# Expert weight streaming: loading some weight parts in smaller pieces, with per-piece arrival waits and an earlier release of half a slot

A Trainium2 kernel in raw Bass, reviewed for correctness before it was run.

## The reference

~~~python
import jax, jax.numpy as jnp
from jax import lax
import numpy as np
D_MODEL = 1024
BATCH = 1
SEQ = 512
DEPTH = 1
HEAD_DIM = 64
A_Q_HEADS = 8
A_KV_HEADS = 2
A_GROUP = A_Q_HEADS // A_KV_HEADS
B_GROUPS = ((128, 1), (512, 4), (2048, 16))
B_HEADS_PER_GROUP = 4
B_HEADS = B_HEADS_PER_GROUP * len(B_GROUPS)
GRID_W = 64
ROPE_THETA = 10000.0
Q_BLOCK = 128
N_EXPERTS = 16
EXPERT_FF = 1024
EC_CAPACITY_FACTOR = 2
NORM_EPS = 1e-6
NEG_INF = -1e30
A_Q_W = A_Q_HEADS * HEAD_DIM
A_KV_W = A_KV_HEADS * HEAD_DIM
B_W = B_HEADS * HEAD_DIM
B_OUT_W = B_HEADS_PER_GROUP * HEAD_DIM
N_IN = A_Q_W + 2 * A_KV_W + 3 * B_W + 2 * D_MODEL
kernel_name = "hybrid_gqa2drope_dilated_alibi_ecmoe"
def rms_norm(x, g):
    xf = x.astype(jnp.float32)
    y = xf * lax.rsqrt(jnp.mean(xf * xf, axis=-1, keepdims=True) + NORM_EPS)
    return (y * g.astype(jnp.float32)).astype(x.dtype)
def axial_rope_tables(seq):
    rows = seq // GRID_W
    row_id = jnp.repeat(jnp.arange(rows, dtype=jnp.float32), GRID_W)
    col_id = jnp.tile(jnp.arange(GRID_W, dtype=jnp.float32), rows)
    half = HEAD_DIM // 2
    inv_freq = 1.0 / (ROPE_THETA ** (jnp.arange(0, half, 2, dtype=jnp.float32) / half))
    ang_r = row_id[:, None] * inv_freq[None, :]
    ang_c = col_id[:, None] * inv_freq[None, :]
    return (jnp.cos(ang_r)[:, None, :], jnp.sin(ang_r)[:, None, :],
            jnp.cos(ang_c)[:, None, :], jnp.sin(ang_c)[:, None, :])
def _rotate(x, cos, sin):
    n = x.shape[-1] // 2
    x1, x2 = x[..., :n], x[..., n:]
    return jnp.concatenate([x1 * cos - x2 * sin, x2 * cos + x1 * sin], axis=-1)
def apply_axial_rope(x, tables):
    cos_r, sin_r, cos_c, sin_c = tables
    xf = x.astype(jnp.float32)
    half = HEAD_DIM // 2
    out = jnp.concatenate([_rotate(xf[..., :half], cos_r, sin_r),
                           _rotate(xf[..., half:], cos_c, sin_c)], axis=-1)
    return out.astype(x.dtype)
def axial_gqa_attention(q, k, v, q_g, k_g):
    bsz, seq, _ = q.shape
    q = rms_norm(q.reshape(bsz, seq, A_Q_HEADS, HEAD_DIM), q_g)
    k = rms_norm(k.reshape(bsz, seq, A_KV_HEADS, HEAD_DIM), k_g)
    v = v.reshape(bsz, seq, A_KV_HEADS, HEAD_DIM)
    tables = axial_rope_tables(seq)
    q = apply_axial_rope(q, tables) * (HEAD_DIM ** -0.5)
    k = apply_axial_rope(k, tables)
    q = q.reshape(bsz, seq, A_KV_HEADS, A_GROUP, HEAD_DIM)
    def block(s0):
        qb = lax.dynamic_slice_in_dim(q, s0, Q_BLOCK, axis=1)
        s = jnp.einsum('bqkgd,bskd->bkgqs', qb, k).astype(jnp.float32)
        p = jax.nn.softmax(s, axis=-1).astype(v.dtype)
        return jnp.einsum('bkgqs,bskd->bqkgd', p, v)
    starts = jnp.arange(seq // Q_BLOCK, dtype=jnp.int32) * Q_BLOCK
    o = lax.map(block, starts)
    return jnp.moveaxis(o, 0, 1).reshape(bsz, seq, A_Q_W)
def dilated_window_attention(q, k, v):
    bsz, seq, _ = q.shape
    n_g = len(B_GROUPS)
    q = q.reshape(bsz, seq, n_g, B_HEADS_PER_GROUP, HEAD_DIM) * (HEAD_DIM ** -0.5)
    k = k.reshape(bsz, seq, n_g, B_HEADS_PER_GROUP, HEAD_DIM)
    v = v.reshape(bsz, seq, n_g, B_HEADS_PER_GROUP, HEAD_DIM)
    qs = [q[:, :, gi] for gi in range(n_g)]
    ks = [k[:, :, gi] for gi in range(n_g)]
    vs = [v[:, :, gi] for gi in range(n_g)]
    slopes = jnp.exp2(-8.0 * jnp.arange(1, B_HEADS + 1, dtype=jnp.float32) / B_HEADS)
    slopes = slopes.reshape(n_g, B_HEADS_PER_GROUP)
    def block(s0):
        t = s0 + jnp.arange(Q_BLOCK, dtype=jnp.int32)
        outs, lses = [], []
        for gi, (window, dil) in enumerate(B_GROUPS):
            n_side = window // (2 * dil)
            off = np.arange(-n_side, n_side + 1, dtype=np.int32) * dil
            idx = t[:, None] + jnp.asarray(off)[None, :]
            valid = (idx >= 0) & (idx < seq)
            idxc = jnp.clip(idx, 0, seq - 1)
            qb = lax.dynamic_slice_in_dim(qs[gi], s0, Q_BLOCK, axis=1)
            kg = ks[gi][:, idxc]
            vg = vs[gi][:, idxc]
            s = jnp.einsum('bqhd,bqkhd->bhqk', qb, kg).astype(jnp.float32)
            s = s - slopes[gi][:, None, None] * jnp.abs(jnp.asarray(off, jnp.float32))[None, None, :]
            s = jnp.where(valid[None, None], s, NEG_INF)
            lse = jax.nn.logsumexp(s, axis=-1)
            p = jnp.exp(s - lse[..., None]).astype(vg.dtype)
            outs.append(jnp.einsum('bhqk,bqkhd->bqhd', p, vg))
            lses.append(lse)
        w = jax.nn.softmax(jnp.stack(lses, axis=0), axis=0)
        w = jnp.swapaxes(w, 2, 3)[..., None]
        o = jnp.sum(jnp.stack(outs, axis=0).astype(jnp.float32) * w, axis=0)
        return o.astype(v.dtype)
    starts = jnp.arange(seq // Q_BLOCK, dtype=jnp.int32) * Q_BLOCK
    o = lax.map(block, starts)
    return jnp.moveaxis(o, 0, 1).reshape(bsz, seq, B_OUT_W)
def expert_choice_swiglu(h, w_router, w_gate, w_up, w_down):
    bsz, seq, dm = h.shape
    cap = EC_CAPACITY_FACTOR * seq // N_EXPERTS
    aff = jax.nn.softmax(jnp.einsum('bsd,de->bse', h, w_router).astype(jnp.float32), axis=-1)
    g, idx = lax.top_k(jnp.swapaxes(aff, 1, 2), cap)
    xin = jax.vmap(lambda hb, ib: hb[ib])(h, idx)
    a = jnp.einsum('becd,edf->becf', xin, w_gate)
    u = jnp.einsum('becd,edf->becf', xin, w_up)
    y = jnp.einsum('becf,efd->becd', jax.nn.silu(a) * u, w_down) * g[..., None].astype(h.dtype)
    return jax.vmap(lambda ib, yb: jnp.zeros((seq, dm), yb.dtype).at[ib.reshape(-1)].add(yb.reshape(-1, dm)))(idx, y)
def setup_inputs(seed: int = 0) -> dict:
    key = jax.random.key(seed)
    ks = jax.random.split(key, 16)
    f32 = jnp.float32
    nrm = lambda k, shape, fan_in: jax.random.normal(k, shape, f32) * (fan_in ** -0.5)
    gain = lambda k, shape: 1.0 + 0.02 * jax.random.normal(k, shape, f32)
    return {
        "x": jax.random.normal(ks[0], (BATCH, SEQ, D_MODEL), f32),
        "norm1_g": gain(ks[1], (DEPTH, D_MODEL)),
        "w_in": nrm(ks[2], (DEPTH, D_MODEL, N_IN), D_MODEL),
        "b_gates": 0.1 * jax.random.normal(ks[3], (DEPTH, 2 * D_MODEL), f32),
        "q_norm_g": gain(ks[4], (DEPTH, HEAD_DIM)),
        "k_norm_g": gain(ks[5], (DEPTH, HEAD_DIM)),
        "w_o_a": nrm(ks[6], (DEPTH, A_Q_W, D_MODEL), A_Q_W),
        "w_o_b": nrm(ks[7], (DEPTH, B_OUT_W, D_MODEL), B_OUT_W),
        "w_out": nrm(ks[8], (DEPTH, D_MODEL, D_MODEL), D_MODEL),
        "norm2_g": gain(ks[9], (DEPTH, D_MODEL)),
        "w_router": nrm(ks[10], (DEPTH, D_MODEL, N_EXPERTS), D_MODEL),
        "w_gate": nrm(ks[11], (DEPTH, N_EXPERTS, D_MODEL, EXPERT_FF), D_MODEL),
        "w_up": nrm(ks[12], (DEPTH, N_EXPERTS, D_MODEL, EXPERT_FF), D_MODEL),
        "w_down": nrm(ks[13], (DEPTH, N_EXPERTS, EXPERT_FF, D_MODEL), EXPERT_FF),
        "normf_g": gain(ks[14], (D_MODEL,)),
    }
def reference(x, norm1_g, w_in, b_gates, q_norm_g, k_norm_g, w_o_a, w_o_b, w_out,
              norm2_g, w_router, w_gate, w_up, w_down, normf_g):
    splits = np.cumsum([A_Q_W, A_KV_W, A_KV_W, B_W, B_W, B_W, D_MODEL])
    for l in range(DEPTH):
        h = rms_norm(x, norm1_g[l])
        z = jnp.einsum('bsd,dn->bsn', h, w_in[l])
        qa, ka, va, qb, kb, vb, ga, gb = jnp.split(z, splits, axis=-1)
        gate_a = jax.nn.sigmoid(ga + b_gates[l, :D_MODEL])
        gate_b = jax.nn.sigmoid(gb + b_gates[l, D_MODEL:])
        ya = jnp.einsum('bsc,cd->bsd', axial_gqa_attention(qa, ka, va, q_norm_g[l], k_norm_g[l]), w_o_a[l])
        yb = jnp.einsum('bsc,cd->bsd', dilated_window_attention(qb, kb, vb), w_o_b[l])
        x = x + jnp.einsum('bsc,cd->bsd', gate_a * ya + gate_b * yb, w_out[l])
        x = x + expert_choice_swiglu(rms_norm(x, norm2_g[l]), w_router[l], w_gate[l], w_up[l], w_down[l])
    return rms_norm(x, normf_g)
_drawn_inputs = setup_inputs
def setup_inputs(seed=0):
    import zlib
    import numpy as np
    out = dict(_drawn_inputs(seed))
    spreads = {}
    factors = {'norm1_g': 7.175,
     'b_gates': 7.675,
     'q_norm_g': 8.0,
     'k_norm_g': 8.0,
     'norm2_g': 3.278,
     'normf_g': 2.876}
    for name, (base, spread) in spreads.items():
        noise = np.random.default_rng([zlib.crc32(name.encode()), seed]).standard_normal(out[name].shape)
        drawn = base * np.exp(spread * noise) if base else spread * noise
        out[name] = __import__('jax').numpy.asarray(drawn.astype(out[name].dtype))
    for name, factor in factors.items():
        out[name] = (out[name] * factor).astype(out[name].dtype)
    return out
~~~

## The kernel before

This version passed the check below.

Parts that the change does not touch are left out, as marked.

~~~python
import math
from contextlib import ExitStack
import numpy as np
import concourse.bass as bass
from concourse import mybir
ALU = mybir.AluOpType
ACT = mybir.ActivationFunctionType
F32 = mybir.dt.float32
F32R = mybir.dt.float32r
AX = mybir.AxisListType.X
P = 128
SEQ = 512
D = 1024
NT = SEQ // P
KC = D // P
HD = 64
A_HEADS, A_KV = 8, 2
B_GROUPS = ((128, 1), (512, 4), (2048, 16))
NG = len(B_GROUPS)
B_HPG = 4
B_HEADS = NG * B_HPG
A_Q_W, A_KV_W, B_W = A_HEADS * HD, A_KV * HD, B_HEADS * HD
NE = 16
FF = 1024
CAP = 2 * SEQ // NE
EPS = 1e-6
GRID_W = 64
ROPE_THETA = 10000.0
FAR = 1e32
HUGE = 3e38
KIB = 1024
COL_A = 0
COL_BQ = A_Q_W + 2 * A_KV_W
COL_BK = COL_BQ + B_W
COL_BV = COL_BK + B_W
COL_GA = COL_BV + B_W
COL_GB = COL_GA + D
RING = 4
SLOTS = 16
FIRST_PARTED, LAST_PARTED = range(8, 14), range(92, 96)
ONCE = (16, 7)
HALF_OUT = D // P // 2
SCALE = HD ** -0.5
SLOPES = [2.0 ** (-8.0 * (i + 1) / B_HEADS) for i in range(B_HEADS)]
def strips_in_order():
    out = [("a", i) for i in range((A_Q_W + 2 * A_KV_W) // P)]
    out += [("v", i) for i in (4, 5, 0, 1, 2, 3)]
    for hp in range(B_HPG // 2):
        out += [(kind, g, hp) for kind in "qk" for g in range(NG)]
    for j in range(KC):
        out += [("ga", j), ("gb", j), ("wo", j)]
    return out + [("out", i) for i in range(D // P)]
def encoder_block(nc, x, norm1_g, w_in, b_gates, q_norm_g, k_norm_g, w_o_a, w_o_b, w_out, norm2_g,
                  w_router, w_gate, w_up, w_down, normf_g, identity, rope, distance, slots, out):
    strips = strips_in_order()
    at = {s: n for n, s in enumerate(strips)}
    w_in_k = w_in[0].rearrange("(k p) n -> p k n", p=P)
    w_oa_k = w_o_a[0].rearrange("(k p) n -> p k n", p=P)
    w_ob_k = w_o_b[0].rearrange("(k p) n -> p k n", p=P)
    w_out_k = w_out[0].rearrange("(k p) n -> p k n", p=P)
    x_t = x[0].rearrange("(i c) d -> i c d", c=NT)
    out_t = out[0].rearrange("(i c) d -> i c d", c=NT)
    OA, OB = A_Q_W // P, B_HPG * HD // P
    base = (nc.sbuf_base + 31) // 32 * 32
    def sb(name, shape, kib, dt=F32):
        return nc.alloc_sbuf_tensor_at(name, [P] + shape, dt, offset=base + int(kib * KIB))
    hT_hi = sb("hT_hi", [KC, SEQ], 0, F32R)
    hT_lo = sb("hT_lo", [KC, SEQ], 16, F32R)
    w_raw = sb("w_raw", [RING, KC, P], 32)
    w_hi = sb("w_hi", [RING, KC, P], 48, F32R)
    w_lo = sb("w_lo", [RING, KC, P], 64, F32R)
    first_hi = sb("first_hi", [2, KC, P], 80, F32R)
# ... lines 73 to 112 left out
    LANES = 32 + NE
# ... lines 114 to 134 left out
    HALF = KC // 2
    PART = HALF // 2
    wide_slot = [sb(f"wslot{i}", [HALF * D], kib) for i, kib in
                 enumerate((W0 + 32, 0, 16, W0 + 48, 32, 64, W0 + 64, W0 + 80))]
    wslot = [wide[:, PART * D * i:PART * D * (i + 1)].rearrange("p (k n) -> p k n", n=D)
             for wide in wide_slot for i in range(2)]
    wslot += [sb(f"wslot_once{i}", [PART, D], 48 + 8 * i) for i in range(2)]
    xn_hi = sb("xn_hi", [NT, D], W0, F32R)
    xn_lo = sb("xn_lo", [NT, D], W0 + 16, F32R)
# ... lines 144 to 171 left out
    with ExitStack() as ctx:
        def sem(name):
            return ctx.enter_context(nc.semaphore(name))
        psum = ctx.enter_context(nc.psum_tensor("psum", [P, 8, 512], F32))
# ... lines 176 to 202 left out
        hT_lo_done = sem("hT_lo_done")
        proj_done = sem("proj_done")
        proj_read_act = sem("proj_read_act")
        proj_read_dve = sem("proj_read_dve")
        dve_step = sem("dve_step")
        first_gates_open = sem("first_gates_open")
        a_sumsq = sem("a_sumsq")
        a_ms = sem("a_ms")
        a_rstd = sem("a_rstd")
        a_parts = sem("a_parts")
        a_turned = sem("a_turned")
        a_turned_read = sem("a_turned_read")
        score_done = sem("score_done")
        nmax_done = sem("nmax_done")
        exp_done = sem("exp_done")
        probs_normed = sem("probs_normed")
        probs_turned = sem("probs_turned")
        pT_done = sem("pT_done")
        pv_done = sem("pv_done")
        o_hi_done = sem("o_hi_done")
        o_lo_done = sem("o_lo_done")
        col_hi_done = sem("col_hi_done")
        branch_done = sem("branch_done")
        gates_used = sem("gates_used")
        merged = sem("merged")
        silu_half = sem("silu_half")
        m_hi_done = sem("m_hi_done")
        m_lo_done = sem("m_lo_done")
        w_slot_in = [sem(f"w_slot_in{i}") for i in range(SLOTS + len(ONCE))]
        w_slot_used = [sem(f"w_slot_used{i}") for i in range(SLOTS + len(ONCE))]
        router_in = sem("router_in")
        gf_in = sem("gf_in")
        ones_row_set = sem("ones_row_set")
        gf_spread = sem("gf_spread")
        gf_done = sem("gf_done")
        sumsq2 = sem("sumsq2")
        ssq2_summed = sem("ssq2_summed")
        rstd2 = sem("rstd2")
        xn_hi_done = sem("xn_hi_done")
        xn_lo_done = sem("xn_lo_done")
        x2_turned = sem("x2_turned")
        h2T_act_done = sem("h2T_act_done")
        h2T_dve_done = sem("h2T_dve_done")
        w_rt_scaled = sem("w_rt_scaled")
        four_sum_set = sem("four_sum_set")
        w_rt_gap_set = sem("w_rt_gap_set")
        four_parts_done = sem("four_parts_done")
        four_parts_read = sem("four_parts_read")
        logits_done = sem("logits_done")
        route_turned = sem("route_turned")
        smax_done = sem("smax_done")
        sexp_done = sem("sexp_done")
        aff_done = sem("aff_done")
        aff_hi_done = sem("aff_hi_done")
        aff_lo_done = sem("aff_lo_done")
        eight_taken = sem("eight_taken")
        least_done = sem("least_done")
        masks_set = sem("masks_set")
        later_done = sem("later_done")
        within_done = sem("within_done")
        xn_copied = sem("xn_copied")
# ... lines 264 to 302 left out
        NA = A_HEADS * NT
        RES0 = g_at[("res", 0, 0)]
        N_COL = 2 * NG * 2
        N_TOK = 4 * NT
        def raw_home(n):
            kind, i = strips[n][0:2]
            if n < 14:
                return RING + i % 2 if (kind, i) in (("a", 0), ("a", 1), ("v", 4), ("v", 5)) or n >= 12 else \
                    i - 2 if kind == "a" else i
            return n % RING
        def before_in_home(n, homes=raw_home):
            return max((m for m in range(n) if homes(m) == homes(n)), default=None)
        def part_home(n):
            return ("out", n) if strips[n][0] == "out" and strips[n][1] < HALF_OUT else raw_home(n)
        def probs_of(u):
            return (probs_a if u < NA else probs_b)[u % 3]
        def wait_probs_free(eng, u):
            before = u - 3 if u < NA else max(u - 3, NA - 1)
            if before >= 0:
                eng.wait_ge(probs_turned, before + 1)
        def column(of, u):
            return of[:, u % 4:u % 4 + 1]
        def res_part(p, c):
            if p < 2 and (p, c) != (1, NT - 1):
                return HALF_OUT * p, HALF_OUT
            return HALF_OUT + 2 * (p - 1), 2
        def tile_summed(eng, c, p=None):
            if p is None:
                p = 2 if c == NT - 1 else 1
            eng.wait_ge(proj_read_dve, N_COL + g_at[("res", p, c)] - RES0 + 1)
        HALVES = [(w, h, e) for e in range(2) for h in range(2) for w in (w_gate, w_up)]
        HALVES += [(w_down, h, e) for e in range(2) for h in range(2)]
        PAIRS = NE // 2
        def part_at(p, matrix, h, e, k):
            return 2 * (len(HALVES) * p + HALVES.index((matrix, h, e))) + k // PART
        def parted(half):
            return half < SLOTS // 2 or half in FIRST_PARTED or half in LAST_PARTED
        def place_of(m):
            if m in ONCE:
                return SLOTS + ONCE.index(m)
            if m in (1, 2):
                return 3 - m
            return (m - sum(n < m for n in ONCE)) % SLOTS
        N_PARTS = 2 * len(HALVES) * PAIRS
        tenants = [[m for m in range(N_PARTS) if place_of(m) == i] for i in range(SLOTS + len(ONCE))]
        def turn_of(m):
            return tenants[place_of(m)].index(m)
        def wait_part_used(eng, m):
            eng.wait_ge(w_slot_used[place_of(m)], turn_of(m) + 1)
        def wait_place_free(eng, m):
            if turn_of(m):
                eng.wait_ge(w_slot_used[place_of(m)], turn_of(m))
        def wait_part_in(eng, m):
            if m % 2 and not parted(m // 2):
                return
            own = [n for n in tenants[place_of(m)] if n <= m and (n % 2 == 0 or parted(n // 2))]
            eng.wait_ge(w_slot_in[place_of(m)], 16 * len(own))
        col_groups = [g for g in groups if g[0] == "col"]
        N_COL_A = 2 * NG + 1
        A_LEAD = 3
        A_FILL = [min(N_COL_A * KC, A_LEAD + 2 + (i + 1) * (N_COL_A * KC - A_LEAD - 2) // (NA - 2)) for i in range(NA)]
        B_FILL = ([2, 3, 4, 5, 6, 8, 8, 8], [3, 6, 8, 8, 11, 14, 16, 16])
        def filled_at(plan, g):
            return next(i for i, steps in enumerate(plan) if steps >= KC * (g + 1))
        def q_of(hp, hh, g):
            if hp and g == 0:
                return qB_next[:, hh, :]
            if hp and g == 1:
                return (oT_hi, oT_lo)[hh][:, OA + 1, :]
            return qB[:, g, hh, :]
        SUM_BANKS = {0: 0, 1: 2, 3: 6, 2: 4}
        SUM_TILES = list(SUM_BANKS)
        LAST_PIECES = [(c, f) for c in SUM_TILES for f in range(2)]
        OUT_PIECES = [(0, 0), (0, 1), (3, 0), (1, 0), (3, 1), (1, 1), (2, 0), (2, 1)]
        def sum_of(c, f):
            return bank[SUM_BANKS[c] + f]
        def wait_sum(eng, c, f):
            eng.wait_ge(scattered, 8 * (PAIRS - 1) + LAST_PIECES.index((c, f)) + 1)
        LOW_BY_POOL = [(3, 0), (2, 1), (3, 1)]
        def added_bank(c, f):
            return 4 + 2 * (c % 2) + f
        def xin_count(p, f):
            return 2 * p + f + 2
        def wait_split(eng, n):
            eng.wait_ge(w_split, n + 1)
        def parts_of(n):
            k = OA + OB if strips[n][0] == "wo" else KC
            home = raw_home(n)
            if home >= RING:
                return [w[:, home - RING] for w in (first_raw, first_hi, first_lo)]
            if strips[n][0] == "out" and strips[n][1] < HALF_OUT:
                return [w_raw[:, home]] + [w[:, strips[n][1]] for w in (out_hi, out_lo)]
            return [w[:, home, 0:k, :] for w in (w_raw, w_hi, w_lo)]
        def tok_parts(kind, i):
            return (first_hi[:, 0:2], first_lo[:, 0:2]) if (kind, i) in (("a", 0), ("v", 4)) else (w_hi[:, 0:4], w_lo[:, 0:4])
        def wait_used(eng, n):
            kind, i = strips[n][0:2]
            if kind in "av":
                eng.wait_ge(proj_done, g_at[("tok", kind, (i >= 2) * 2 if kind == "a" else (i >= 4) * 4, NT - 1)] + 1)
            elif kind in "qk":
                eng.wait_ge(proj_done, g_at[("col",) + strips[n]] + 1)
            elif kind == "wo":
                eng.wait_ge(branch_done, 2 * (i + 1))
            else:
                eng.wait_ge(proj_done, g_at[("gate", i, int(kind == "gb"))] + 1)
        block = ctx.enter_context(nc.Block())
        @block.sync
        def _(sp):
            def load_x(c):
                sp.dma_start(x_in[:, c, :], x_t[:, c, :]).then_inc(x_tile_in[c], 16)
            def load_strip(n):
                s = strips[n]
                home, before = raw_home(n), before_in_home(n)
                if before is not None:
                    wait_split(sp, before)
                raw = first_raw[:, home - RING] if home >= RING else w_raw[:, home]
                done = w_raw_in[home]
                if s[0] == "wo":
                    cols = slice(P * s[1], P * (s[1] + 1))
                    sp.dma_start(raw[:, 0:OA, :], w_oa_k[:, :, cols]).then_inc(done, 16)
                    sp.dma_start(raw[:, OA:OA + OB, :], w_ob_k[:, :, cols]).then_inc(done, 16)
                    return
                if s[0] == "out":
                    sp.dma_start(raw, w_out_k[:, :, P * s[1]:P * (s[1] + 1)]).then_inc(done, 16)
                    return
                if s[0] == "q":
                    col = COL_BQ + (s[1] * B_HPG + 2 * s[2]) * HD
                elif s[0] == "k":
                    col = COL_BK + (s[1] * B_HPG + 2 * s[2]) * HD
                else:
                    col = {"a": COL_A, "v": COL_BV, "ga": COL_GA, "gb": COL_GB}[s[0]] + P * s[1]
                sp.dma_start(raw, w_in_k[:, :, col:col + P]).then_inc(done, 16)
            def rows_of(half):
                p, entry = divmod(half, len(HALVES))
                matrix, h, e = HALVES[entry]
                return matrix[0, 2 * p + e].rearrange("(h p k) n -> h p (k n)", h=2, p=P)[h]
            def load_part(m):
                n = PART * D
                place = place_of(m)
                wait_place_free(sp, m)
                sp.dma_start(wslot[place][:, :, :].rearrange("p k n -> p (k n)"),
                             rows_of(m // 2)[:, n * (m % 2):n * (m % 2) + n]).then_inc(w_slot_in[place], 16)
            def load_half(half):
                if parted(half):
                    load_part(2 * half)
                    load_part(2 * half + 1)
                    return
                wait_place_free(sp, 2 * half)
                wait_place_free(sp, 2 * half + 1)
                place = place_of(2 * half)
                sp.dma_start(wide_slot[place // 2][:, :], rows_of(half)).then_inc(w_slot_in[place], 16)
            load_x(0)
            for n in range(len(strips)):
                load_strip(n)
                if n == 1:
                    for c in range(1, NT):
                        load_x(c)
                if strips[n] == ("wo", 2):
                    sp.wait_ge(pv_done, OA + OB)
                    load_part(0)
                    load_part(2)
                if strips[n] == ("out", D // P - 1):
                    sp.wait_ge(branch_done, 2 * KC)
                    for c in range(NT):
                        sp.dma_start(x2[:, c, :], x_t[:, c, :]).then_inc(x_again_in[c], 16)
                    sp.wait_ge(proj_done, g_at[("gate", KC - 1, 1)] + 1)
                    load_part(1)
                    load_part(3)
            load_half(2)
            sp.wait_ge(m_lo_done, KC)
            load_part(6)
            load_part(8)
            wait_split(sp, len(strips) - 1)
            load_part(9)
            load_part(10)
            sp.wait_ge(proj_done, len(groups))
            for m in (7, 11, 12, 13, 14, 15, 16, 17):
                load_part(m)
            for half in range(9, len(HALVES) * PAIRS):
                load_half(half)
            for n, (c, f) in enumerate(OUT_PIECES):
                cols = slice(SEQ * f, SEQ * f + SEQ)
                if c == 1:
                    sp.wait_ge(fin_act_done, f + 1)
                else:
                    sp.wait_ge(fin_done, sum(t != 1 for t, _ in OUT_PIECES[:n + 1]))
                sp.dma_start(out_t[:, c, cols], fin[:, c, cols]).then_inc(out_written, 16)
            sp.wait_ge(out_written, 16 * 2 * NT)
        @block.gpsimd
        def _(pool):
            pool.memset(neg_half, -0.5).then_inc(neg_half_set, 1)
            pool.memset(aff_wide[:, :, NE:2 * NE], 0.0).then_inc(masks_set, 1)
            pool.wait_ge(neg_half_set, 1)
            def power(sums, into, n, width, counted, done, first):
                pool.tensor_scalar(into, sums, 1.0 / width, EPS, ALU.mult, ALU.add).then_inc(counted, 1)
                pool.wait_ge(counted, first + 1)
                pool.tensor_tensor(into, into, neg_half[:, 0:n], ALU.pow).then_inc(done, 1)
            def two_part_power(first_sum, second_sum, into, summed, n, begun, b, counted, done, first):
                pool.tensor_scalar(first_sum, first_sum, 1.0 / D, EPS, ALU.mult, ALU.add).then_inc(begun, 1)
                pool.wait_ge(begun, b)
                pool.wait_ge(summed, n)
                pool.tensor_scalar(into, second_sum, 1.0 / D, first_sum, ALU.mult, ALU.add).then_inc(counted, 1)
                pool.wait_ge(counted, first + 1)
                pool.tensor_tensor(into, into, neg_half[:, 0:1], ALU.pow).then_inc(done, 1)
            def rstd_of_x(c):
                pool.wait_ge(sumsq_done, c + 1)
# ... lines 509 to 528 left out
            for n, (c, h) in enumerate(LOW_BY_POOL):
                pool.wait_ge(xn_copied, n + 1)
                cols = slice(SEQ * h, SEQ * h + SEQ)
                pool.tensor_tensor(xn_lo[:, c, cols], xn_raw[n % 2][:, :], xn_hi[:, c, cols].bitcast(F32),
                                   ALU.subtract).then_inc(xn_lo_pool, 1)
# ... lines 534 to 540 left out
        def _(act_):
# ... lines 542 to 552 left out
            def split_hi(n):
                home, before = raw_home(n), before_in_home(n, part_home)
                arrived = sum(2 if strips[m][0] == "wo" else 1 for m in range(n + 1) if raw_home(m) == home)
                act_.wait_ge(w_raw_in[home], 16 * arrived)
                if part_home(n) != home:
                    act_.wait_ge(pv_done, OA + OB)
                elif before is not None:
                    wait_used(act_, before)
                raw, hi, _ = parts_of(n)
# ... lines 562 to 730 left out
            for n in range(len(strips) - RING, len(strips)):
                split_hi(n)
            def square_x2(n, c, p, cols, into):
                tile_summed(act_, c, p)
                if n:
                    act_.wait_ge(sumsq2, n)
                act_.activation(squares2[:, cols], x2[:, c, cols], ACT.Square, accum_out=into).then_inc(sumsq2, 1)
            def square_tile(c):
                square_x2(c, c, None, slice(0, D), ssq[:, c:c + 1])
# ... lines 740 to 765 left out
            for step, c in ((square_tile, 0), (square_tile, 1), (read_h2, 0), (read_h2, 1), (high_xn, 0),
# ... lines 767 to 769 left out
                step(c)
            act_.wait_ge(proj_done, len(groups))
            for n, (c, h) in enumerate(LOW_BY_POOL):
                cols = slice(SEQ * h, SEQ * h + SEQ)
# ... lines 774 to 783 left out
            def high_sum(c):
                act_.wait_ge(added, 8 * (PAIRS - 2) + 2 * c + 2)
                if c == 2:
                    act_.wait_ge(sum_lo_done, 1)
                act_.activation(sum_hi[SUM_TILES.index(c)][:, :], x2[:, c, :], ACT.Copy).then_inc(sum_hi_done, 1)
            def read_first_xin(n):
                act_.wait_ge(gathered, n + 1)
# ... lines 791 to 854 left out
        def _(pe):
            def split_product(out_, k, n_k, stat, mov):
# ... lines 857 to 859 left out
                return pe.matmul(out_, s_lo, m_hi, start=False, stop=(k == n_k - 1))
            def keep_clock(n, into=tp[1]):
                for _ in range(n):
                    pe.matmul(into[:, 0:P], ident[:, :], ident[:, :], start=True, stop=True)
# ... lines 864 to 870 left out
            def pp_take(n):
                before = [m for m in range(n) if bank_of[m] == bank_of[n]]
                if before:
                    m = before[-1]
                    if by_act[m]:
                        pe.wait_ge(proj_read_act, sum(by_act[:m + 1]))
                    else:
                        pe.wait_ge(proj_read_dve, m + 1 - sum(by_act[:m + 1]))
            def res_steps(p, c, k0, k1, parts_done=None):
                n, (first, width) = g_at[("res", p, c)], res_part(p, c)
                if k0 == 0:
# ... lines 882 to 893 left out
            def tok_group(kind, i, c):
# ... lines 895 to 901 left out
                mm.then_inc(proj_done, 1)
            def col_steps(group, n0, k0, k1):
                n = g_at[group]
                if k0 == 0:
# ... lines 906 to 1090 left out
            for j in range(KC):
# ... lines 1092 to 1100 left out
                for b, (k0, k1) in enumerate(((0, OA), (OA, OA + OB))):
                    for k in range(k0, k1):
                        mm = split_product(tp[2 * (j % 2) + b][:, :], k - k0, k1 - k0,
                                           [w[:, n0 % RING, k, :] for w in (w_hi, w_lo)],
                                           [t[:, k, :] for t in (oT_hi, oT_lo)])
                    mm.then_inc(branch_done, 1)
            def turn_x2(c, p=None, k0=0, k1=KC):
                tile_summed(pe, c, p)
                if c >= 2 and k0 == 0:
                    pe.wait_ge(h2T_act_done, c - 1)
                    pe.wait_ge(h2T_dve_done, c - 1)
                for k in range(k0, k1):
                    t = pe.transpose(tp[2 * (c % 2) + k // HALF][:, P * (k % HALF):P * (k % HALF) + P],
                                     x2[:, c, P * k:P * k + P], ident[:, :])
                t.then_inc(x2_turned, 1)
            def route(c, k0=0, k1=KC):
                pe.wait_ge(h2T_act_done, c + 1)
                pe.wait_ge(h2T_dve_done, c + 1 + (k0 > 0))
                if c >= 2:
                    pe.wait_ge(smax_done, c - 1)
                for k in range(k0, k1):
                    mm = pe.matmul(bank[logit_bank[c]][:, 0:NE], h2T[:, c % 2, k, :], w_rt[:, k, :],
                                   start=(k == 0), stop=(k == KC - 1))
                if k1 == KC:
                    mm.then_inc(logits_done, 1)
            def route_two():
# ... lines 1127 to 1139 left out
            def turn_aff(j):
                two = aff_wide[:, 2 * j:2 * j + 2, :].rearrange("p c e -> p (c e)")[:, 0:LANES]
                return pe.transpose(bank[0][0:LANES, P * j:P * j + P], two, ident[:, :])
            for k0, k1 in ((0, KC - 1), (KC - 1, KC)):
                for c in range(2):
                    res_steps(0, c, k0, k1, m_lo_done)
            res_steps(0, 2, 0, KC)
            res_steps(0, 3, 0, KC)
# ... lines 1148 to 1185 left out
            pe.matmul(bank[1][:, NE:2 * NE], all_rows[:, :], within[:, 0, :, NT - 1], start=False, stop=True,
                      skip_group_check=True).then_inc(route_turned, 1)
            def gather_slots(p, into):
                pe.wait_ge(pick_done, NT + p)
                if p:
# ... lines 1191 to 1193 left out
                for c in range(NT):
                    mm = pe.matmul(into[:, 0:4], pick[:, c, :, :], aff_parts[:, c, 2 * p:2 * p + 2, :],
                                   start=(c == 0), stop=(c == NT - 1))
                mm.then_inc(slots_gathered, 1)
            def gather_first(c, n):
                cols = slice(2 * P * n, 2 * P * n + 2 * P)
                for part in (xn_hi, xn_lo):
                    mm = pe.matmul(bank[6 + n][:, 0:2 * P], pick[:, c, :, :], part[:, c, cols],
                                   start=(c == 0 and part is xn_hi), stop=(c == NT - 1 and part is xn_lo))
                if c == NT - 1:
                    mm.then_inc(gathered, 1)
# ... lines 1205 to 1210 left out
            def gather(p, f):
                if p >= 2:
                    pe.wait_ge(added, 8 * (p - 1))
                if p == 0:
                    pe.wait_ge(xin_read, 2)
                    pe.wait_ge(xn_lo_pool, 3)
                cols = slice(SEQ * f, SEQ * f + SEQ)
                for c in range(NT):
                    for part in (xn_hi, xn_lo):
                        mm = pe.matmul(bank[6 + f][:, :], pick[:, c, :, :], part[:, c, cols],
                                       start=(c == 0 and part is xn_hi), stop=(c == NT - 1 and part is xn_lo))
                mm.then_inc(gathered, 1)
            def turn_xin(p, f):
                pe.wait_ge(xin_read, xin_count(p, f))
                for k in range(HALF):
                    t = pe.transpose(bank[6 + f][:, P * k:P * k + P], xin_of[f][:, P * k:P * k + P], ident[:, :])
                t.then_inc(xin_turned, 1)
            def turn_pick(p, into):
                for c in range(NT):
                    t = pe.transpose(into[:, P * c:P * c + P],
                                     pick[:, c, :, :].rearrange("p a s -> p (a s)").bitcast(F32),
                                     ident[:, :])
                t.then_inc(give_turned, 1)
            def gate_up(p, e, between):
                for h in range(2):
                    if p or h:
                        pe.wait_ge(xin_done, xin_count(p, h))
                    if h == 0 and p == PAIRS - 1 and e:
                        pe.wait_ge(gf_done, 2)
                    if h == 0 and p:
                        pe.wait_ge(actT_done, 2 * p - 1 + e)
                        if e == 0:
                            pe.wait_ge(slot_aff_done, 4 * (p + 1))
                        else:
                            pe.wait_ge(give_done, p + 1)
                    steps = [(n, k) for n in range(2) for k in range(HALF)]
                    if p == e == h == 0:
                        steps.sort(key=lambda step: step[1] // PART)
                    for step, (n, k) in enumerate(steps):
                        m = part_at(p, (w_gate, w_up)[n], h, e, k)
                        if k % PART == 0:
                            wait_part_in(pe, m)
                        if p == e == h == 0 and k % PART == 0:
                            pe.wait_ge(xin_done, k // PART + 1)
                        for f in range(2):
                            mm = pe.matmul(bank[2 * e + n][CAP * f:CAP * f + CAP, :],
                                           xinT[:, HALF * h + k, CAP * e:CAP * e + CAP],
                                           wslot[place_of(m)][:, k % PART, SEQ * f:SEQ * f + SEQ],
                                           start=(h == 0 and k == 0), stop=(h == 1 and k == HALF - 1))
                        if k % PART == PART - 1:
                            mm.then_inc(w_slot_used[place_of(m)], 1)
                        between(2 * HALF * h + step)
            def turn_act(i):
                pe.wait_ge(act_done, i + 1)
                for k in range(NT):
                    part = act[:, i % 2, :].rearrange("p (i k) -> p k i", k=NT)[:, k, :]
                    t = pe.transpose(bank[2 * (i % 2)][:, P * k:P * k + P], part, ident[:, :])
                t.then_inc(act_turned, 1)
            def down(p, e, between):
                pe.wait_ge(actT_done, 2 * p + e + 1)
                if p:
                    pe.wait_ge(y_lo_done, 4 * (p - 1) + 2 * e + 2)
                    if p < PAIRS - 1 or e == 0:
                        pe.wait_ge(added, 8 * p)
                elif e == 0:
                    pe.wait_ge(give_done, 1)
                else:
                    pe.wait_ge(slot_aff_done, 4)
                for h in range(2):
                    for k in range(HALF):
                        m = part_at(p, w_down, h, e, k)
                        if k % PART == 0:
                            wait_part_in(pe, m)
                        for f in range(2):
                            mm = pe.matmul(bank[4 + e][CAP * f:CAP * f + CAP, :],
                                           actT[:, e, k, CAP * h:CAP * h + CAP],
                                           wslot[place_of(m)][:, k % PART, SEQ * f:SEQ * f + SEQ],
                                           start=(h == 0 and k == 0), stop=(h == 1 and k == HALF - 1))
                        if k % PART == PART - 1:
                            mm.then_inc(w_slot_used[place_of(m)], 1)
                        between(HALF * h + k)
            def scatter(p, tiles):
                pe.wait_ge(give_done, p + 1)
                pe.wait_ge(y_lo_done, 4 * p + 4)
                for c in tiles:
                    for f in range(2):
                        if c >= 2:
                            pe.wait_ge(added, 8 * p + 2 * (c - 2) + f + 1)
                        elif c and p + 1 < PAIRS:
                            pe.wait_ge(xin_done, xin_count(p + 1, f))
                        for part in (y_hi, y_lo):
                            mm = pe.matmul(bank[added_bank(c, f)][:, :], give[:, p % 2, P * c:P * c + P],
                                           part[:, SEQ * f:SEQ * f + SEQ], start=(part is y_hi), stop=(part is y_lo))
                        mm.then_inc(scattered, 1)
            keep_clock(3)
            pe.wait_ge(xn_lo_done, 5)
            pe.wait_ge(xn_lo_pool, 1)
            for c in range(NT):
                pe.wait_ge(pick_done, c + 1)
                gather_first(c, 0)
            for c in range(NT - 1):
                gather_first(c, 1)
            turn_first_xin(0)
            gather_first(NT - 1, 1)
            def between_gates(p):
# ... lines 1316 to 1324 left out
                def others(step):
                    if step == 5:
                        scatter(p - 1, (0, 1))
                    if step == 8 and p == PAIRS - 1:
                        spread_gf()
                    if step == 11 and p == PAIRS - 1:
                        scatter(p - 1, (2, 3))
                return others if p else first
# ... lines 1333 to 1340 left out
            def add_rows(c, f):
                n = SUM_TILES.index(c)
                pe.wait_ge(ident_r_done, 1)
                pe.wait_ge(sum_lo_done, n + 1)
# ... lines 1345 to 1377 left out
            def between_second_downs(p):
                def turn(step):
                    if p + 1 < PAIRS:
                        if step == 3:
                            turn_xin(p + 1, 0)
                            turn_xin(p + 1, 1)
                            turn_pick(p + 1, bank[3])
                    elif step == 1:
                        pe.wait_ge(actT_done, 2 * p + 2)
                        add_rows(1, 0)
# ... lines 1388 to 1411 left out
        def _(dve):
# ... lines 1413 to 1423 left out
            def low_hT(c):
                dve.wait_ge(hT_hi_done, c + 1)
                cols = slice(P * c, P * c + P)
                dve.tensor_tensor(hT_lo[:, :, cols], turned_two[c % 2], hT_hi[:, :, cols].bitcast(F32),
                                  ALU.subtract).then_inc(hT_lo_done, 1)
# ... lines 1429 to 1455 left out
            NH = A_HEADS + A_KV
# ... lines 1457 to 1603 left out
            def add_residual(p, c):
# ... lines 1605 to 1610 left out
                dve.tensor_tensor(part, part, bank[bank_of[n]][:, 0:P * width], ALU.add).then_inc(proj_read_dve, 1)
            def read_h2(c, n=None, k0=HALF, k1=KC):
                dve.wait_ge(x2_turned, c + 1 if n is None else n)
                if c >= 2 and k0 == HALF:
# ... lines 1615 to 1704 left out
            def make_pick(p, tiles=range(NT)):
# ... lines 1706 to 1709 left out
                if p:
                    dve.wait_ge(give_turned, p)
                dve.tensor_tensor(pick[:, part, :, :], place, own, ALU.is_equal).then_inc(pick_done, 1)
            def read_first_turned(n):
                dve.wait_ge(xin_turned, n + 1)
# ... lines 1715 to 1745 left out
            def low_y(p, e):
                for f in range(2):
                    dve.wait_ge(y_hi_done, 4 * p + 2 * e + f + 1)
                    rows, cols = slice(CAP * e, CAP * e + CAP), slice(SEQ * f, SEQ * f + SEQ)
                    dve.tensor_tensor(y_lo[rows, cols], bank[4 + e][CAP * f:CAP * f + CAP, :],
                                      y_hi[rows, cols].bitcast(F32), ALU.subtract).then_inc(y_lo_done, 1)
            def add(p, tiles=range(NT)):
                for n in range(2 * tiles[0], 2 * tiles[-1] + 2):
# ... lines 1754 to 1799 left out
            def finish(c):
                dve.wait_ge(rstd3, SUM_TILES.index(c) + 1)
                for f in range(2):
                    cols = slice(SEQ * f, SEQ * f + SEQ)
# ... lines 1804 to 1812 left out
_INS = ["x", "norm1_g", "w_in", "b_gates", "q_norm_g", "k_norm_g", "w_o_a", "w_o_b", "w_out", "norm2_g",
        "w_router", "w_gate", "w_up", "w_down", "normf_g"]
def shape_constants():
# ... lines 1816 to 1837 left out
    slots = np.tile(np.arange(1, CAP + 1, dtype=f), (P, 1))
    return {"identity": np.eye(P, dtype=f), "rope": rope.reshape(P, 2, NT, HD), "distance": distance,
            "slots": slots}
def kernel(**inputs):
# ... lines 1842 to 1846 left out
    for name, a in given.items():
        arrays[f"in_{name}"] = a
        args[name] = nc.dram_tensor(f"in_{name}", a.shape, mybir.dt.from_np(a.dtype), kind="ExternalInput").ap()
    out = nc.dram_tensor("out", (1, SEQ, D), F32, kind="ExternalOutput").ap()
# ... lines 1851 to 1854 left out
~~~

## The change

The change shortens two stalls in the expert weight stream. The first six parts that reuse a slot (`IN_TWO`) are each loaded as two rows, and the first row is loaded as soon as the matmuls on the old tenant's first row are done, which a new semaphore `half_used` signals. The last two parts of the whole stream arrive in two and three pieces, so the tensor engine can start on each piece as it lands. `wait_piece_in` replaces `wait_part_in` and counts pieces instead of whole parts on each slot's arrival semaphore.

~~~diff
--- before.py
+++ after.py
@@ -38,8 +38,9 @@
 RING = 4
 SLOTS = 16
 FIRST_PARTED, LAST_PARTED = range(8, 14), range(92, 96)
 ONCE = (16, 7)
+IN_TWO = range(SLOTS + len(ONCE), SLOTS + len(ONCE) + 6)
 HALF_OUT = D // P // 2
 SCALE = HD ** -0.5
 SLOPES = [2.0 ** (-8.0 * (i + 1) / B_HEADS) for i in range(B_HEADS)]
 def strips_in_order():
@@ -229,8 +230,9 @@
         m_hi_done = sem("m_hi_done")
         m_lo_done = sem("m_lo_done")
         w_slot_in = [sem(f"w_slot_in{i}") for i in range(SLOTS + len(ONCE))]
         w_slot_used = [sem(f"w_slot_used{i}") for i in range(SLOTS + len(ONCE))]
+        half_used = sem("half_used")
         router_in = sem("router_in")
         gf_in = sem("gf_in")
         ones_row_set = sem("ones_row_set")
         gf_spread = sem("gf_spread")
@@ -351,13 +353,20 @@
             eng.wait_ge(w_slot_used[place_of(m)], turn_of(m) + 1)
         def wait_place_free(eng, m):
             if turn_of(m):
                 eng.wait_ge(w_slot_used[place_of(m)], turn_of(m))
-        def wait_part_in(eng, m):
-            if m % 2 and not parted(m // 2):
+        def pieces_of(m):
+            if m == N_PARTS - 1:
+                return [(0, 1, 0, 2), (1, 2, 0, 1), (1, 2, 1, 2)]
+            if m == N_PARTS - 2 or m in IN_TWO:
+                return [(k, k + 1, 0, 2) for k in range(PART)]
+            return [(0, PART, 0, 2)]
+        def wait_piece_in(eng, m, k, f):
+            begins = [(k0, f0) for k0, _, f0, _ in pieces_of(m)]
+            if (m % 2 and not parted(m // 2)) or (k, f) not in begins:
                 return
-            own = [n for n in tenants[place_of(m)] if n <= m and (n % 2 == 0 or parted(n // 2))]
-            eng.wait_ge(w_slot_in[place_of(m)], 16 * len(own))
+            past = sum(len(pieces_of(n)) for n in tenants[place_of(m)] if n < m and (n % 2 == 0 or parted(n // 2)))
+            eng.wait_ge(w_slot_in[place_of(m)], 16 * (past + begins.index((k, f)) + 1))
         col_groups = [g for g in groups if g[0] == "col"]
         N_COL_A = 2 * NG + 1
         A_LEAD = 3
         A_FILL = [min(N_COL_A * KC, A_LEAD + 2 + (i + 1) * (N_COL_A * KC - A_LEAD - 2) // (NA - 2)) for i in range(NA)]
@@ -436,13 +445,22 @@
                 p, entry = divmod(half, len(HALVES))
                 matrix, h, e = HALVES[entry]
                 return matrix[0, 2 * p + e].rearrange("(h p k) n -> h p (k n)", h=2, p=P)[h]
             def load_part(m):
-                n = PART * D
                 place = place_of(m)
-                wait_place_free(sp, m)
-                sp.dma_start(wslot[place][:, :, :].rearrange("p k n -> p (k n)"),
-                             rows_of(m // 2)[:, n * (m % 2):n * (m % 2) + n]).then_inc(w_slot_in[place], 16)
+                rows = rows_of(m // 2).rearrange("p (k n) -> p k n", n=D)[:, PART * (m % 2):PART * (m % 2) + PART, :]
+                for k0, k1, f0, f1 in pieces_of(m):
+                    if m in IN_TWO and k0 == 0:
+                        sp.wait_ge(half_used, m - IN_TWO[0] + 1)
+                    else:
+                        wait_place_free(sp, m)
+                    cols = slice(SEQ * f0, SEQ * f1)
+                    into, out_of = wslot[place][:, k0:k1, cols], rows[:, k0:k1, cols]
+                    if f1 - f0 == 2:
+                        into, out_of = (t.rearrange("p k n -> p (k n)") for t in (into, out_of))
+                    else:
+                        into, out_of = into[:, 0, :], out_of[:, 0, :]
+                    sp.dma_start(into, out_of).then_inc(w_slot_in[place], 16)
             def load_half(half):
                 if parted(half):
                     load_part(2 * half)
                     load_part(2 * half + 1)
@@ -1247,10 +1265,9 @@
                     if p == e == h == 0:
                         steps.sort(key=lambda step: step[1] // PART)
                     for step, (n, k) in enumerate(steps):
                         m = part_at(p, (w_gate, w_up)[n], h, e, k)
-                        if k % PART == 0:
-                            wait_part_in(pe, m)
+                        wait_piece_in(pe, m, k % PART, 0)
                         if p == e == h == 0 and k % PART == 0:
                             pe.wait_ge(xin_done, k // PART + 1)
                         for f in range(2):
                             mm = pe.matmul(bank[2 * e + n][CAP * f:CAP * f + CAP, :],
@@ -1258,8 +1275,10 @@
                                            wslot[place_of(m)][:, k % PART, SEQ * f:SEQ * f + SEQ],
                                            start=(h == 0 and k == 0), stop=(h == 1 and k == HALF - 1))
                         if k % PART == PART - 1:
                             mm.then_inc(w_slot_used[place_of(m)], 1)
+                        elif m < len(IN_TWO):
+                            mm.then_inc(half_used, 1)
                         between(2 * HALF * h + step)
             def turn_act(i):
                 pe.wait_ge(act_done, i + 1)
                 for k in range(NT):
@@ -1278,11 +1297,10 @@
                     pe.wait_ge(slot_aff_done, 4)
                 for h in range(2):
                     for k in range(HALF):
                         m = part_at(p, w_down, h, e, k)
-                        if k % PART == 0:
-                            wait_part_in(pe, m)
                         for f in range(2):
+                            wait_piece_in(pe, m, k % PART, f)
                             mm = pe.matmul(bank[4 + e][CAP * f:CAP * f + CAP, :],
                                            actT[:, e, k, CAP * h:CAP * h + CAP],
                                            wslot[place_of(m)][:, k % PART, SEQ * f:SEQ * f + SEQ],
                                            start=(h == 0 and k == 0), stop=(h == 1 and k == HALF - 1))
~~~

## The check

The check is the build for the chip, then a run in the instruction-level simulator with its race detector on. The run must end, and the outputs must be finite and agree with the reference within bounds. The ways it can end:

A. it passes
B. a data race: two accesses to the same memory (SBUF, PSUM or DRAM) that nothing orders, a PSUM bank conflict among them
C. a semaphore race: a wait that different increments can meet, or an increment or clear that is not ordered with a wait and can change what the wait sees
D. deadlock or hang: instructions wait on each other for ever, whether the build finds the cycle, the simulator stops, or the run times out
E. NaN or inf turns up in an output or on the way
F. wrong values: finite, but they differ from the reference by more than the check allows
G. a read of memory that was never written or still holds another tile's data, or an access out of bounds
H. the build refuses the kernel: no space, an operand or instruction that the hardware rules do not allow, or a check of the builder such as low-precision accumulation
I. the chip stops the program with an error

## The review, before the run

**Slot mapping and early release.** `IN_TWO` is parts 18 to 23. `place_of` puts them in places 0 to 5, whose first tenants are parts 0, 2, 1, 3, 4, 5 in that order.

In `gate_up(0, 0)` the h = 0 steps are sorted by `step[1] // PART`. The PE therefore uses parts 0, 2, 1, 3, then 4, 5 at h = 1. `elif m < len(IN_TWO)` increments `half_used` once per part at `k % PART == 0`, on the f = 1 matmul, so the values 1 to 6 arrive in place order. SP waits `m - IN_TWO[0] + 1`, which is 1 for part 18 up to 6 for part 23. Each wait covers the right old row. `m` includes p, so later pairs add nothing.

**Data overlap in a half-released slot.** The early DMA writes `wslot[place][:, 0:1, :]` while the PE still reads row 1. The bytes are disjoint. The second row still goes through `wait_place_free`. Safe.

**Arrival totals.**
- Place 0 holds 0, 18, 34 and so on. Part 18 waits 32 and 48, and part 34 waits 16 * (3 + 1) = 64, which matches 16 + 32 + 16.
- Part 190 is in place 12. All its earlier even or parted tenants have one piece each.
- Part 191 is in place 13. Its only counted earlier tenant is part 14, so it waits 32, 48, 64.
- Odd parts of wide loads are skipped on both sides. The totals agree.

**Shapes.** `rows` splits a contiguous DRAM run again. `into` and `out_of` are both [128, 1024], [128, 2048] or [128, 512]. The `f1 - f0 == 1` case occurs only with one k row, so `[:, 0, :]` drops nothing. Safe.

**Deadlock.** SP loads parts 0 to 17 before half 9. The `half_used` waits depend only on PE work that needs those parts. SP waits in the order in which the PE produces. No cycle is visible.

**What the arrival waits mean.** This place deserves the least trust. Every piece of one part increments the same semaphore, `.then_inc(w_slot_in[place], 16)`, and the PE now waits for intermediate values.

For part 190, SP issues both row DMAs back to back, because both pass the same `wait_place_free`. The PE waits `16 * (past + 1)` before row 0 and `16 * (past + 2)` before row 1. Nothing makes the second DMA wait until the first has landed, or until the PE has passed its first wait. Part 191 does the same with three DMAs and three thresholds: 32, 48, 64.

Parts 18 to 23 have the same shape. For part 18, row 0 is issued after `half_used` >= 1 and row 1 after `w_slot_used[0]` >= 1. Neither is ordered against the PE's wait for 32 in `down(0, 0)`. Starting from 16, the 32 can come from row 0's increments, row 1's, or a mixture.

The Trainium skill's DMA page says that completion is not FIFO per issuing engine. It also says that two DMAs in flight on one semaphore can satisfy an earlier threshold before the earlier DMA has landed. The shared SP queue is therefore no answer.

The code before the change avoided this. A slot had one DMA per tenant, and the next was issued only after `w_slot_used`. `x_tile_in[c]` and `x_again_in[c]` are separate semaphores per tile. The two "wo" DMAs share one semaphore but are waited for as a total of both, and `out_written` is waited for only at its total. The new thresholds are the only visible waits between DMAs that can be in flight together.

A detector that takes DMA completions as unordered should report a wait that different increments can meet. It could instead report the row-0 write against the matmul read. If it takes one queue as ordered, the version passes.

**Other points.** One more semaphore is a small budget risk. PSUM use, start and stop flags and numerics are unchanged.

Chances: A 25, B 7, C 60, D 2, E 1, F 1, G 1, H 2, I 1.

Forecast: C.

## The result

The version failed with a semaphore race.

~~~text
SemaphoreRace: PE (I-4296) waits for semaphore $158 w_slot_in0 >= 32, which can be met by SP (I-306) (incremented it to 32) and also by SP (I-308) (incremented it to 48): on hardware the wait may pass after either.
~~~

## The repair

A later version passed the same check. Against the failing version:

~~~diff
--- before.py
+++ after.py
@@ -224,19 +224,19 @@
         o_lo_done = sem("o_lo_done")
         col_hi_done = sem("col_hi_done")
         branch_done = sem("branch_done")
         gates_used = sem("gates_used")
         merged = sem("merged")
         silu_half = sem("silu_half")
         m_hi_done = sem("m_hi_done")
         m_lo_done = sem("m_lo_done")
         w_slot_in = [sem(f"w_slot_in{i}") for i in range(SLOTS + len(ONCE))]
-        w_slot_used = [sem(f"w_slot_used{i}") for i in range(SLOTS + len(ONCE))]
+        parts_used = sem("parts_used")
         half_used = sem("half_used")
         router_in = sem("router_in")
         gf_in = sem("gf_in")
         ones_row_set = sem("ones_row_set")
         gf_spread = sem("gf_spread")
         gf_done = sem("gf_done")
         sumsq2 = sem("sumsq2")
         ssq2_summed = sem("ssq2_summed")
         rstd2 = sem("rstd2")
@@ -341,37 +341,43 @@
             return half < SLOTS // 2 or half in FIRST_PARTED or half in LAST_PARTED
         def place_of(m):
             if m in ONCE:
                 return SLOTS + ONCE.index(m)
             if m in (1, 2):
                 return 3 - m
             return (m - sum(n < m for n in ONCE)) % SLOTS
         N_PARTS = 2 * len(HALVES) * PAIRS
         tenants = [[m for m in range(N_PARTS) if place_of(m) == i] for i in range(SLOTS + len(ONCE))]
-        def turn_of(m):
-            return tenants[place_of(m)].index(m)
+        def use_of(m):
+            return 3 - m if m in (1, 2) else m
         def wait_part_used(eng, m):
-            eng.wait_ge(w_slot_used[place_of(m)], turn_of(m) + 1)
+            eng.wait_ge(parts_used, use_of(m) + 1)
         def wait_place_free(eng, m):
-            if turn_of(m):
-                eng.wait_ge(w_slot_used[place_of(m)], turn_of(m))
+            turn = tenants[place_of(m)].index(m)
+            if turn:
+                wait_part_used(eng, tenants[place_of(m)][turn - 1])
         def pieces_of(m):
             if m == N_PARTS - 1:
                 return [(0, 1, 0, 2), (1, 2, 0, 1), (1, 2, 1, 2)]
             if m == N_PARTS - 2 or m in IN_TWO:
                 return [(k, k + 1, 0, 2) for k in range(PART)]
             return [(0, PART, 0, 2)]
         def wait_piece_in(eng, m, k, f):
             begins = [(k0, f0) for k0, _, f0, _ in pieces_of(m)]
             if (m % 2 and not parted(m // 2)) or (k, f) not in begins:
                 return
-            past = sum(len(pieces_of(n)) for n in tenants[place_of(m)] if n < m and (n % 2 == 0 or parted(n // 2)))
-            eng.wait_ge(w_slot_in[place_of(m)], 16 * (past + begins.index((k, f)) + 1))
+            n = begins.index((k, f))
+            if n:
+                eng.wait_ge(w_rest_in[m, n], 16)
+                return
+            own = [t for t in tenants[place_of(m)] if t <= m and (t % 2 == 0 or parted(t // 2))]
+            eng.wait_ge(w_slot_in[place_of(m)], 16 * len(own))
+        w_rest_in = {(m, n): sem(f"w_rest_in{m}_{n}") for m in range(N_PARTS) for n in range(1, len(pieces_of(m)))}
         col_groups = [g for g in groups if g[0] == "col"]
         N_COL_A = 2 * NG + 1
         A_LEAD = 3
         A_FILL = [min(N_COL_A * KC, A_LEAD + 2 + (i + 1) * (N_COL_A * KC - A_LEAD - 2) // (NA - 2)) for i in range(NA)]
         B_FILL = ([2, 3, 4, 5, 6, 8, 8, 8], [3, 6, 8, 8, 11, 14, 16, 16])
         def filled_at(plan, g):
             return next(i for i, steps in enumerate(plan) if steps >= KC * (g + 1))
         def q_of(hp, hh, g):
             if hp and g == 0:
@@ -442,30 +448,30 @@
                     col = {"a": COL_A, "v": COL_BV, "ga": COL_GA, "gb": COL_GB}[s[0]] + P * s[1]
                 sp.dma_start(raw, w_in_k[:, :, col:col + P]).then_inc(done, 16)
             def rows_of(half):
                 p, entry = divmod(half, len(HALVES))
                 matrix, h, e = HALVES[entry]
                 return matrix[0, 2 * p + e].rearrange("(h p k) n -> h p (k n)", h=2, p=P)[h]
             def load_part(m):
                 place = place_of(m)
                 rows = rows_of(m // 2).rearrange("p (k n) -> p k n", n=D)[:, PART * (m % 2):PART * (m % 2) + PART, :]
-                for k0, k1, f0, f1 in pieces_of(m):
+                for n, (k0, k1, f0, f1) in enumerate(pieces_of(m)):
                     if m in IN_TWO and k0 == 0:
                         sp.wait_ge(half_used, m - IN_TWO[0] + 1)
                     else:
                         wait_place_free(sp, m)
                     cols = slice(SEQ * f0, SEQ * f1)
                     into, out_of = wslot[place][:, k0:k1, cols], rows[:, k0:k1, cols]
                     if f1 - f0 == 2:
                         into, out_of = (t.rearrange("p k n -> p (k n)") for t in (into, out_of))
                     else:
                         into, out_of = into[:, 0, :], out_of[:, 0, :]
-                    sp.dma_start(into, out_of).then_inc(w_slot_in[place], 16)
+                    sp.dma_start(into, out_of).then_inc(w_rest_in[m, n] if n else w_slot_in[place], 16)
             def load_half(half):
                 if parted(half):
                     load_part(2 * half)
                     load_part(2 * half + 1)
                     return
                 wait_place_free(sp, 2 * half)
                 wait_place_free(sp, 2 * half + 1)
                 place = place_of(2 * half)
                 sp.dma_start(wide_slot[place // 2][:, :], rows_of(half)).then_inc(w_slot_in[place], 16)
@@ -1269,19 +1275,19 @@
                         wait_piece_in(pe, m, k % PART, 0)
                         if p == e == h == 0 and k % PART == 0:
                             pe.wait_ge(xin_done, k // PART + 1)
                         for f in range(2):
                             mm = pe.matmul(bank[2 * e + n][CAP * f:CAP * f + CAP, :],
                                            xinT[:, HALF * h + k, CAP * e:CAP * e + CAP],
                                            wslot[place_of(m)][:, k % PART, SEQ * f:SEQ * f + SEQ],
                                            start=(h == 0 and k == 0), stop=(h == 1 and k == HALF - 1))
                         if k % PART == PART - 1:
-                            mm.then_inc(w_slot_used[place_of(m)], 1)
+                            mm.then_inc(parts_used, 1)
                         elif m < len(IN_TWO):
                             mm.then_inc(half_used, 1)
                         between(2 * HALF * h + step)
             def turn_act(i):
                 pe.wait_ge(act_done, i + 1)
                 for k in range(NT):
                     part = act[:, i % 2, :].rearrange("p (i k) -> p k i", k=NT)[:, k, :]
                     t = pe.transpose(bank[2 * (i % 2)][:, P * k:P * k + P], part, ident[:, :])
                 t.then_inc(act_turned, 1)
@@ -1299,19 +1305,19 @@
                     for k in range(HALF):
                         m = part_at(p, w_down, h, e, k)
                         for f in range(2):
                             wait_piece_in(pe, m, k % PART, f)
                             mm = pe.matmul(bank[4 + e][CAP * f:CAP * f + CAP, :],
                                            actT[:, e, k, CAP * h:CAP * h + CAP],
                                            wslot[place_of(m)][:, k % PART, SEQ * f:SEQ * f + SEQ],
                                            start=(h == 0 and k == 0), stop=(h == 1 and k == HALF - 1))
                         if k % PART == PART - 1:
-                            mm.then_inc(w_slot_used[place_of(m)], 1)
+                            mm.then_inc(parts_used, 1)
                         between(HALF * h + k)
             def scatter(p, tiles):
                 pe.wait_ge(give_done, p + 1)
                 pe.wait_ge(y_lo_done, 4 * p + 4)
                 for c in tiles:
                     for f in range(2):
                         if c >= 2:
                             pe.wait_ge(added, 8 * p + 2 * (c - 2) + f + 1)
                         elif c and p + 1 < PAIRS:
~~~

## Which parts matter

Each of these was run through the same check:

- only the part of the repair at lines 451 to 451 (from `for k0, k1, f0, f1 in pieces_of(m):`) of the failing version: failed with a semaphore race, as before
- the repair without its part at lines 462 to 462 (from `sp.dma_start(into, out_of).then_inc(w_slot_in[place], 16)`) of the failing version: failed with a semaphore race, as before

## Why

**The fault.** `load_part` sends every piece of a part to one semaphore: `sp.dma_start(into, out_of).then_inc(w_slot_in[place], 16)`. `wait_piece_in` then gives each piece its own threshold on that semaphore: `16 * (past + begins.index((k, f)) + 1)`. For a part in several pieces, every threshold but the last is an intermediate value while a later piece's DMA may already be in flight.

**The arithmetic behind the message.** Place 0 holds parts 0, 18, 34 and so on.

1. Part 0 is one DMA and brings `w_slot_in0` to 16.
2. Part 18 is in `IN_TWO`, so it is two DMAs. SP issues row 0 after `half_used` >= 1, which would bring the count to 32.
3. SP issues row 1 after `w_slot_used[0]` >= 1, which would bring it to 48. Both conditions come from the PE's work on part 0.
4. Part 18 is the first part of the second `w_down` half of expert 0. The PE needs it in `down(0, 0)` at `h = 1`, `k = 0`, and there `past` is 1, so it waits for 32.

Nothing on SP between the two DMAs waits for row 0 to land or for the PE to pass its wait. The increments that would make 32 and 48 are therefore both unordered against the wait. The message's values 32 and 48 match these two DMAs.

The later wait for 48 is sound. The next increment on this semaphore belongs to part 34, and SP issues that only after the PE has used part 18.

Parts 19 to 23, 190 and 191 are built the same way. The message names only place 0, so whether the detector would name the others is not shown.

**What removes it.** The cure has two inseparable halves, with a table to serve them:

- the DMA line now increments `w_rest_in[m, n] if n else w_slot_in[place]`;
- `wait_piece_in` waits for `w_rest_in[m, n]` >= 16 when `n` is not zero, and otherwise for `16 * len(own)` on `w_slot_in`;
- `w_rest_in` allocates one semaphore per later piece, nine in all: six for `IN_TWO`, one for part 190 and two for part 191.

Each later piece now has a semaphore with a single DMA, waited for at its full 16. `w_slot_in[place]` again gets at most one DMA's increments per tenant. The DMA behind the next increment is issued only after the PE has passed its wait for the value before (for parts 0 to 5, once `half_used` shows that their first row has been used), so no other increment can meet the wait. This is a real cure, because it gives each DMA in flight its own completion count.

**What the runs of parts decide.** The `enumerate` line alone still fails, as it only supplies `n`. The whole repair without the `then_inc` line also fails as before. That run includes `parts_used`, `use_of` and the new waits, so none of these cures the race while all pieces still increment `w_slot_in`.

**What has nothing to do with it.** Replacing the 18 `w_slot_used` semaphores by `parts_used` changes how a slot's release is counted, and the message concerns arrival. It does free 17 semaphores, against nine added. Whether the repair would build and pass with `w_slot_used` kept was not run, so the evidence does not settle whether that space was needed.

## On a chip

It could do harm: the Trainium skill's DMA page says that a semaphore counts engines that finish independently, and reports stale data on trn2 when two DMAs in flight shared one semaphore. Here `w_slot_in0` could reach 32 partly through row 1's completions, and the `down` matmuls would read row 0 bytes that had not landed, giving wrong values with no error. Whether it shows depends on timing; no chip run is shown.

## The review in hindsight

The review was right in letter and in cause. The deciding step was to ask what each new threshold means, and not only whether the totals agree. It first found the totals consistent (part 34 waits 64, "which matches 16 + 32 + 16"), then noted that "the PE now waits for intermediate values".

It checked both SP conditions for part 18, `half_used` >= 1 and `w_slot_used[0]` >= 1, and concluded: "Neither is ordered against the PE's wait for 32 in `down(0, 0)`." That is the very wait the tool reports, with the same value.

It also compared the new code with the old rule of one load per tenant, released by `w_slot_used`, which showed why the earlier version had been safe. It did not accept the single SP queue as an ordering. It kept 25 for a pass in case the detector did, and the run closed that question.

## What to carry to other kernels

When a load is split into several DMAs so that a consumer can start on the first piece, check every intermediate threshold on the completion semaphore. Matching totals are not enough: ask whether the DMA behind the next increment can be issued before the consumer has passed its wait. If it can, and its issuer does not wait for the earlier pieces to land before issuing it, give each piece its own semaphore and wait for its full 16, because issue from one engine does not order completions.
